# A change to a kernel

A Trainium2 kernel in Tile. Each change is traced through the code before it is run; then its result is given, and at the end why.

## The reference

~~~python
import numpy as np
def setup_inputs():
    batch, seq_len, d_model = (16, 2048, 256)
    return {'w': np.random.randn(d_model).astype(np.float32) * 0.1, 'u': np.random.randn(d_model).astype(np.float32), 'k': np.random.randn(batch, seq_len, d_model).astype(np.float32), 'v': np.random.randn(batch, seq_len, d_model).astype(np.float32)}
def reference(w: np.ndarray, u: np.ndarray, k: np.ndarray, v: np.ndarray) -> np.ndarray:
    batch, seq_len, d_model = k.shape
    output = np.zeros_like(v)
    for b in range(batch):
        aa = np.zeros(d_model, dtype=np.float32)
        bb = np.zeros(d_model, dtype=np.float32)
        pp = np.full(d_model, -1e+38, dtype=np.float32)
        for t in range(seq_len):
            kk = k[b, t, :].copy()
            vv = v[b, t, :].copy()
            ww = u + kk
            qq = np.maximum(pp, ww)
            e1 = np.exp(pp - qq)
            e2 = np.exp(ww - qq)
            output[b, t, :] = (e1 * aa + e2 * vv) / (e1 * bb + e2 + 1e-08)
            ww = pp - w + kk
            qq = np.maximum(ww, kk)
            e1 = np.exp(ww - qq)
            e2 = np.exp(kk - qq)
            aa = e1 * aa + e2 * vv
            bb = e1 * bb + e2
            pp = qq
    return output.astype(np.float32)
import numpy as _np_drawn
_drawn = setup_inputs
def setup_inputs():
    _np_drawn.random.seed(64133007)
    return _drawn()
~~~

## The kernel

This version passes the check below.

~~~python
from contextlib import ExitStack
import concourse.bass as bass
import concourse.tile as tile
from concourse import bass_utils, mybir
from concourse._compat import with_exitstack
F32 = mybir.dt.float32
F32R = mybir.dt.float32r
BF16 = mybir.dt.bfloat16
ALU = mybir.AluOpType
ACT = mybir.ActivationFunctionType
@with_exitstack
def kernel_body(
    ctx: ExitStack,
    tc: tile.TileContext,
    w: bass.AP,
    u: bass.AP,
    k: bass.AP,
    v: bass.AP,
    out: bass.AP,
):
    nc = tc.nc
    pinned = {}
    def K(ins):
        block, e, new = nc.cur_bb.bb, ins.ins.engine, []
        for i in reversed(block.instructions):
            if i.engine == e:
                new.append(i)
                if i.name == pinned.get(e):
                    break
        for a, b in zip(new[1:], new):
            tc.add_manual_dep(b, a.name, mybir.DependencyInfo(
                mybir.DependencyClass.NoSync, mybir.DependencyReason.DATA), reason="order")
        pinned[e] = new[0].name
        return ins
    PE, DVE, SC, POOL, SP = nc.tensor, nc.vector, nc.scalar, nc.gpsimd, nc.sync
    B, T, Dm = k.shape
    HS = 63
    TC = 2 * HS
    T0 = T % TC
    NST = T // TC
    D = 2 * Dm
    GB = T0
    NG = 3
    NH = NG * GB
    AHEAD = 4
    LAG = 10
    RS = 2.0 ** -43
    LNRS = 43 * 0.6931471805599453
    CAP = 68.0
    consts = ctx.enter_context(tc.tile_pool(name="consts", bufs=1))
    kpool = ctx.enter_context(tc.tile_pool(name="kpool", bufs=AHEAD))
    vpool = ctx.enter_context(tc.tile_pool(name="vpool", bufs=AHEAD))
    vbpool = ctx.enter_context(tc.tile_pool(name="vbpool", bufs=2))
    ezpool = ctx.enter_context(tc.tile_pool(name="ezpool", bufs=7))
    rpool = ctx.enter_context(tc.tile_pool(name="rpool", bufs=5))
    small = ctx.enter_context(tc.tile_pool(name="small", bufs=2))
    tiny = ctx.enter_context(tc.tile_pool(name="tiny", bufs=1))
    psd = ctx.enter_context(tc.tile_pool(name="psd", bufs=1, space=bass.MemoryType.PSUM))
    psn = ctx.enter_context(tc.tile_pool(name="psn", bufs=1, space=bass.MemoryType.PSUM))
    pst = ctx.enter_context(tc.tile_pool(name="pst", bufs=1, space=bass.MemoryType.PSUM))
    first_phase = ctx.enter_context(ExitStack())
    psx = first_phase.enter_context(tc.tile_pool(name="psx", bufs=1, space=bass.MemoryType.PSUM))
    pairs = []
    for c in range(NST):
        for p in range(4):
            if (c, p) == (0, 2):
                pairs += [(-1, 0), (-1, 1)]
            pairs.append((c, p))
    NP = len(pairs)
    kr_of, vr_of = {}, {}
    def is_head(n):
        return pairs[n][0] < 0
    def tiles_of(n):
        return 1 if pairs[n] == (-1, 1) else 2
    def head_view(x, g):
        b = 6 * g
        e = min(b + 6, B)
        return e - b, x[b:e, 0:T0, :].rearrange("n t d -> t n d")
    def load(n):
        kr = kpool.tile([128, 4, Dm], F32, tag="kr", name="kr")
        vr = vpool.tile([128, 4, Dm], F32, tag="vr", name="vr")
        kr_of[n], vr_of[n] = kr, vr
        c, p = pairs[n]
        if is_head(n):
            if p == 1:
                K(POOL.memset(kr[64:96, 0:2, :], 0.0))
                K(POOL.memset(vr[64:96, 0:2, :], 0.0))
            for t, x in ((kr, k), (vr, v)):
                for g in range(NG):
                    b = 6 * g + 4 * p
                    e = min(b + 2 * tiles_of(n), B)
                    if b < e:
                        K(SP.dma_start(out=t[g * GB:(g + 1) * GB, 0:e - b, :],
                                        in_=x[b:e, 0:T0, :].rearrange("n t d -> t n d")))
        else:
            t0 = T0 + c * TC
            r = min(128, T - t0)
            for t, x, eng in ((kr, k, SP if n <= AHEAD else POOL), (vr, v, SP if n else SC)):
                K(eng.dma_start(
                    out=t[0:r, :, :], in_=x[4 * p:4 * p + 4, t0:t0 + r, :].rearrange("n t d -> t n d")))
    crow = rpool.tile([128, 2, D], F32, tag="rd", name="crow").rearrange("p i (n d) -> p (i n) d", n=2)
    for r, x in ((96, w), (97, u)):
        K(SC.dma_start(out=crow[r:128:2, :, :], in_=bass.AP(
            tensor=x.tensor, offset=x.offset, ap=[[0, 16], [0, 4], list(x.ap[0])])))
    for n in range(2):
        load(n)
    K(SC.preload_act_table_set("natural_log_exp_and_others"))
    def matrix(name, dt, width=128):
        return consts.tile([128, width], dt, tag=name, name=name)
    GE, NE = ALU.is_ge, ALU.not_equal
    def select(ap, cmp, fill, base, cm, n, step):
        K(POOL.affine_select(out=ap, in_=ap, pattern=[[step, n]], compare_op=cmp,
                             fill=fill, base=base, channel_multiplier=cm))
    def fill(ap, value):
        K(DVE.memset(ap.bitcast(F32) if ap.dtype == F32R else ap, value))
    M1, I1, IO, IOh = [matrix(x, F32) for x in ("M1", "I1", "IO", "IOh")]
    cc = matrix("cc", F32, 8)
    K(POOL.memset(cc, 0.0))
    def unit(j, r):
        select(cc[:, j:j + 1], NE, 1.0, r, -1, 1, 0)
    unit(2, TC)
    unit(3, TC + 1)
    K(POOL.memset(M1, -1.0))
    select(M1, GE, 0.0, -1, -1, 128, 1)
    K(POOL.iota(IO[:, 0:TC], pattern=[[0, 2], [1, HS]], base=0, channel_multiplier=0,
                allow_small_or_imprecise_dtypes=True))
    K(POOL.memset(I1, 0.0))
    select(I1, NE, 1.0, 0, -1, 128, 1)
    K(POOL.memset(cc[:, 4:5], 0.5))
    select(cc[:, 4:5], GE, 0.0, -HS, 1, 1, 0)
    select(cc[:, 4:5], GE, 0.0, TC - 1, -1, 1, 0)
    def head_blocks(f):
        fill(f[0:GB, GB:NH], 0.0)
        fill(f[GB:2 * GB, 2 * GB:NH], 0.0)
    NLE, NLZ, NLEh, NLZh = [matrix(x, F32R) for x in ("NLE", "NLZ", "NLEh", "NLZh")]
    def step_matrices(E, Z, rows, N, io):
        cw, cu = cc[:, rows:rows + 1], cc[:, rows + 1:rows + 2]
        K(DVE.scalar_tensor_tensor(E[:, 0:N], io[:, 0:N], cw, M1[:, 0:N], ALU.mult, ALU.add))
        K(DVE.scalar_tensor_tensor(Z[:, 0:N], I1[:, 0:N], cu, E[:, 0:N], ALU.add, ALU.add))
        K(DVE.tensor_scalar(E[:, 0:N], E[:, 0:N], cw, None, ALU.add))
    for f in (NLE, NLZ):
        fill(f[:, TC:128], 0.0)
    step_matrices(NLE, NLZ, 2, TC, IO)
    for f in (NLE, NLZ):
        fill(f[0:HS, HS:TC], 0.0)
    K(DVE.tensor_single_scalar(NLE[96:128, TC:128], cc[96:128, 2:3].broadcast_to([32, 2]),
                               -0.5 * HS, op=ALU.mult))
    fill(NLE[0:HS, TC:TC + 1], 0.5)
    K(DVE.scalar_tensor_tensor(NLE[:, TC + 1:128], cc[:, 2:3], -0.5 * HS, cc[:, 4:5], ALU.mult, ALU.add))
    for n in range(2, AHEAD):
        load(n)
    kms = [consts.tile([128, 4, Dm], F32R, tag=f"km{j}", name=f"km{j}") for j in range(2)]
    for t in kms:
        K(SC.activation(t[96:128, :, :], crow[96:128, :, :], ACT.Copy))
    OHE, OHV, OHhE, OHhV = [matrix(x, BF16, 56) for x in ("OHE", "OHV", "OHhE", "OHhV")]
    def matrices_for_sums():
        for t, x in ((OHE, 8), (OHV, 24)):
            fill(t, 0.0)
            fill(t[0:HS, x:x + 1], 1.0)
            K(DVE.tensor_single_scalar(t[:, x + 8:x + 9], cc[:, 4:5], 2.0, op=ALU.mult))
        K(DVE.tensor_copy(OHE[:, 40:49:8], cc[:, 2:4]))
    def patterns_for_head():
        unit(0, NH)
        unit(1, NH + 1)
        K(POOL.iota(IOh[:, 0:NH], pattern=[[0, NG], [1, GB]], base=0, channel_multiplier=0,
                    allow_small_or_imprecise_dtypes=True))
        K(POOL.memset(OHhE, 0.0))
        K(POOL.memset(OHhV, 0.0))
        for g in range(NG):
            K(POOL.memset(OHhE[g * GB:(g + 1) * GB, 8 + 3 * g:9 + 3 * g], 1.0))
            K(POOL.memset(OHhV[g * GB:(g + 1) * GB, 24 + 3 * g:25 + 3 * g], 1.0))
            select(OHhE[:, 40 + 3 * g:41 + 3 * g], NE, 1.0, NH + g, -1, 1, 0)
    def matrices_for_head():
        step_matrices(NLEh, NLZh, 0, NH, IOh)
        for f in (NLEh, NLZh):
            head_blocks(f)
            fill(f[:, NH:128], 0.0)
        for g in range(NG):
            fill(NLEh[g * GB:(g + 1) * GB, NH + g:NH + g + 1], 0.5)
        K(DVE.tensor_single_scalar(NLEh[96:98, NH:NH + NG], cc[96:98, 0:1].broadcast_to([2, NG]),
                                   -0.5 * GB, op=ALU.mult))
    Id, IdN, Lh, LhN, Lf, LfN = [matrix(x, BF16) for x in ("Id", "IdN", "Lh", "LhN", "Lf", "LfN")]
    def matrices_for_outputs():
        K(DVE.tensor_copy(Id, I1))
        K(DVE.tensor_single_scalar(IdN, I1, RS, op=ALU.mult))
        for t, s in ((Lh, 1.0), (LhN, RS)):
            K(DVE.tensor_single_scalar(t, M1, -s, op=ALU.mult))
            head_blocks(t)
            fill(t[:, NH:128], 0.0)
    def more_matrices_for_outputs():
        Lx = matrix("Lx", F32)
        K(DVE.tensor_scalar(Lx, M1, -1.0, None, ALU.mult))
        fill(Lx[0:HS, HS:TC], 0.0)
        K(DVE.tensor_scalar(Lx[:, 0:HS], Lx[:, 0:HS], cc[:, 2:3], None, ALU.add))
        K(DVE.tensor_scalar(Lx[:, HS:TC], Lx[:, HS:TC], cc[:, 3:4], None, ALU.add))
        fill(Lx[:, TC:128], 0.0)
        K(DVE.tensor_copy(Lf, Lx))
        K(DVE.tensor_single_scalar(LfN, Lx, RS, op=ALU.mult))
    EZ, X_of, KM = {}, {}, {}
    def round_k(n):
        r = NH if is_head(n) else TC
        i = 2 * tiles_of(n)
        if is_head(n):
            KM[n] = rpool.tile([128, 2, D], F32, tag="rd", name="kmh").rearrange(
                "p i (n d) -> p (i n) d", n=2).bitcast(F32R)
            K(SC.activation(KM[n][96:98], crow[96:98], ACT.Copy))
        else:
            KM[n] = kms[n % 2]
        K(DVE.tensor_copy(KM[n][0:r, 0:i, :], kr_of.pop(n)[0:r, 0:i, :]))
    def logs(n):
        kr = NH + 2 if is_head(n) else 128
        X = psx.tile([128, 2, 2, D], F32, tag="X", name="X")
        km = KM.pop(n).rearrange("p (i n) d -> p i (n d)", i=2)
        for q, m in enumerate((NLEh, NLZh) if is_head(n) else (NLE, NLZ)):
            for i in range(tiles_of(n)):
                K(PE.matmul(X[:, q, i, :], m[0:kr, :], km[0:kr, i, :], start=True, stop=True))
        X_of[n] = X
    def ez_of(n):
        j = 2 * (n % 2)
        return EZ[n // 2][:, :, j:j + tiles_of(n), :]
    def exps(n):
        if n % 2 == 0:
            EZ[n // 2] = ezpool.tile([128, 4, 4, D], BF16, tag="ez", name="ez")
        i = tiles_of(n)
        K(SC.activation(ez_of(n)[:, 0:4:2], X_of.pop(n)[:, :, 0:i, :], ACT.Exp))
    VB = {}
    def cast_v(n):
        r = NH if is_head(n) else TC
        i = 2 * tiles_of(n)
        vb = vbpool.tile([128, 4, Dm], BF16, tag="vb", name="vb")
        K(DVE.tensor_copy(vb[0:r, 0:i, :], vr_of.pop(n)[0:r, 0:i, :]))
        VB[n] = vb
    def times_v(n):
        ez = ez_of(n)
        i = tiles_of(n)
        r = NH if is_head(n) else TC
        vb = VB.pop(n).rearrange("p (i n) d -> p i (n d)", i=2)
        K(DVE.tensor_mul(ez[0:r, 1:4:2], ez[0:r, 0:4:2],
                         vb[0:r, 0:i, :].unsqueeze(1).broadcast_to([r, 2, i, D])))
    TOT, SUMS = {}, {}
    def step_of(n):
        return pairs[n][0]
    def group_of(c, j):
        return 2 * j if c == 0 else 1 + 2 * c + j
    first_of, last_of = {}, {}
    for n, (c, p) in enumerate(pairs):
        first_of.setdefault(c, n)
        last_of[c] = n
    def sums(n):
        c = step_of(n)
        head = c < 0
        if n == first_of[c]:
            TOT[c] = psn.tile([128, D], F32, tag="num", name="num")[0:48] if head else pst.tile(
                [48, D], F32, tag="tot", name="tot")
        for i in range(tiles_of(n)):
            for q in range(2):
                x = 2 * pairs[n][1] + i
                m = ((OHE, OHV), (OHhE, OHhV))[head][q][:, 8 - x:56 - x]
                r = (NH + NG if head else 128) if q == 0 else (NH if head else TC)
                K(PE.matmul(TOT[c], m[0:r, :], ez_of(n)[0:r, q, i, :],
                            start=n == first_of[c] and i == 0 and q == 0,
                            stop=n == last_of[c] and i == tiles_of(n) - 1 and q == 1,
                            skip_group_check=True))
    st, AB = {}, {}
    def copy_sums(c):
        ts = small.tile([48, D], F32, tag="ts", name="ts")
        K(SC.activation(ts, TOT.pop(c), ACT.Copy))
        st[c, "ts"] = ts
    def turn_sums(c):
        ts = st.pop((c, "ts"))
        tt = bank("den", [128, 2, D])[:, 0]
        for d in range(4):
            K(PE.matmul(tt[:, 48 * d:48 * d + 48], ts[:, 128 * d:128 * d + 128], I1[0:48, 0:48],
                        start=d == 0, stop=d == 3, skip_group_check=True))
        st[c, "tt"] = tt
    def split_sums(c):
        tt = st.pop((c, "tt"))[:, 0:192].rearrange("p (k r) -> p r k", k=4)
        t = small.tile([128, 6, 32], F32, tag="tsum", name="tsum")
        K(DVE.tensor_copy(t.rearrange("p r (b k) -> p (r b) k", k=4), tt))
        st[c, "t"] = t
    def state_logs(c):
        lf = tiny.tile([128, 2, 32], F32, tag="lf", name="lf")
        H = 1 if c < 0 else 2
        K(SC.activation(lf[:, 0:H], st[c, "t"][:, 4:4 + H], ACT.Ln))
        st[c, "lf"] = lf
    def state_offsets(c):
        lf = st.pop((c, "lf"))
        S = small.tile([128, 3, 32], F32, tag="S", name="S")
        ex = tiny.tile([128, 4, 32], F32, tag="ex", name="ex")
        if c < 0:
            K(DVE.tensor_copy(S[:, 2, :], lf[:, 0, :]))
            K(DVE.scalar_tensor_tensor(ex[:, 2, :], S[:, 2, :], 0.0, lf[:, 0, :], ALU.max, ALU.subtract))
        else:
            K(DVE.tensor_copy(S[:, 0, :], st.pop((c - 1, "S"))[:, 2, :]))
            for h in range(2):
                K(DVE.scalar_tensor_tensor(S[:, h + 1, :], S[:, h, :], 0.0, lf[:, h, :], ALU.max, ALU.add))
            K(DVE.tensor_scalar(ex[:, 0:2, :], S[:, 1:3, :], -1.0, 0.0, ALU.mult, ALU.max))
            K(DVE.scalar_tensor_tensor(ex[:, 2:4, :], S[:, 1:3, :], 0.0, lf, ALU.max, ALU.subtract))
        st[c, "S"] = S
        st[c, "ex"] = ex
    def state_weights(c):
        g = tiny.tile([128, 4, 32], F32, tag="g", name="g")
        sl = slice(2, 3) if c < 0 else slice(0, 4)
        K(SC.activation(g[:, sl, :], st.pop((c, "ex"))[:, sl, :], ACT.Exp, scale=-2.0))
        st[c, "g"] = g
    def state_chain(c):
        g, t = st.pop((c, "g")), st.pop((c, "t"))[:, 0:4].rearrange("p (q h) x -> p q h x", q=2)
        nxt = small.tile([128, 2, 2, 32], F32, tag="AB", name="AB")
        if c < 0:
            K(DVE.tensor_mul(nxt[:, :, 0, :], t[:, :, 0, :], g[:, 2:3, :].broadcast_to([128, 2, 32])))
        else:
            cur = AB[c]
            tb = tiny.tile([128, 2, 2, 32], F32, tag="tb", name="tb")
            K(DVE.tensor_mul(tb, t, g[:, 2:4, :].unsqueeze(1).broadcast_to([128, 2, 2, 32])))
            for h in range(2):
                dst = cur[:, :, 1, :] if h == 0 else nxt[:, :, 0, :]
                da = tiny.tile([128, 2, 32], F32, tag=f"da{h}", name=f"da{h}")
                K(DVE.tensor_mul(da, cur[:, :, h, :], g[:, h:h + 1, :].broadcast_to([128, 2, 32])))
                K(DVE.tensor_add(dst, da, tb[:, :, h, :]))
        AB[c + 1] = nxt
    def inject_logs(c):
        y = tiny.tile([128, 2, 32], F32, tag="y", name="y")
        K(SC.activation(y, AB[c][:, 0], ACT.Ln, scale=RS))
        st[c, "y"] = y
    def inject_min(c):
        m = tiny.tile([128, 2, 32], F32, tag="m", name="m")
        K(DVE.tensor_scalar(m, st.pop((c, "y")), -0.5, 0.5 * (CAP - LNRS), ALU.mult, ALU.add))
        m2 = tiny.tile([128, 2, 32], F32, tag="m2", name="m2")
        K(DVE.scalar_tensor_tensor(m2, st[c, "S"][:, 0:2, :], 0.0, m, ALU.max, ALU.min))
        st[c, "m"] = m2
    def inject_weights(c):
        f = tiny.tile([128, 2, 32], F32, tag="phi", name="phi")
        K(SC.activation(f, st.pop((c, "m")), ACT.Exp, scale=2.0))
        st[c, "phi"] = f
    def carries(c):
        ab = tiny.tile([128, 2, 2, 2, 16], BF16, tag="ab16", name="ab16")
        cur, f = AB.pop(c), st.pop((c, "phi"))
        for h in range(2):
            K(DVE.tensor_mul(ab[:, h].rearrange("p j q x -> p q j x"),
                             cur[:, :, h, :].rearrange("p q (j x) -> p q j x", j=2),
                             f[:, h, :].rearrange("p (j x) -> p j x", j=2).unsqueeze(1).broadcast_to([128, 2, 2, 16])))
        st[c, "ab"] = ab
    def turn_carries(c):
        d = bank("den", [128, 2, D])[:, 0]
        K(PE.matmul(d[:, 0:128], st.pop((c, "ab")).rearrange("p h j q x -> p (h j q x)"), Id, start=True, stop=True))
        st[c, "d"] = d
    def inject(c):
        row = small.tile([128, 128], BF16, tag="row", name="row")
        K(DVE.tensor_copy(row, st.pop((c, "d"))[:, 0:128]))
        for j in range(2):
            for h in range(2):
                p = 64 * h + 32 * j
                K(SP.dma_start(out=EZ[group_of(c, j)][TC + h:TC + h + 1, 0:2, :, :].rearrange(
                                   "o q i (x c) -> o (q i x) c", c=128),
                               in_=row[p:p + 32, :]))
    DEN, RD, NUM = {}, {}, {}
    wide, turn = [], {"den": 0, "num": 0}
    def widen():
        first_phase.close()
        for name, bufs in (("den", 1), ("num", 2)):
            wide.append(ctx.enter_context(tc.tile_pool(name="wide" + name, bufs=bufs, space=bass.MemoryType.PSUM)))
    def bank(tag, shape):
        pools = [psd, wide[0]] if wide and tag == "den" else [psn, wide[1], wide[1]] if wide else [psd if tag == "den" else psn]
        turn[tag] += 1
        return pools[turn[tag] % len(pools)].tile(shape, F32, tag=tag, name=tag)
    def den(n):
        rl, ri = (NH, NH) if is_head(n) else (128, TC)
        d = bank("den", [128, 2, D])
        for m, r, q in (((Lh if is_head(n) else Lf), rl, 0), (Id, ri, 2)):
            for i in range(tiles_of(n)):
                K(PE.matmul(d[:, i, :], m[0:r, :], ez_of(n)[0:r, q, i, :], start=q == 0, stop=q == 2,
                            skip_group_check=True))
        DEN[n] = d
    def recip(n):
        r = NH if is_head(n) else TC
        i = tiles_of(n)
        rd = rpool.tile([128, 2, D], F32, tag="rd", name="rd")
        K(SC.activation(rd[0:r, 0:i, :], DEN.pop(n)[0:r, 0:i, :], ACT.Ln, scale=RS))
        K(SC.activation(rd[0:r, 0:i, :], rd[0:r, 0:i, :], ACT.Exp, scale=-1.0))
        RD[n] = rd
    def num(n, i):
        if i >= tiles_of(n):
            return
        rl, ri = (NH, NH) if is_head(n) else (128, TC)
        d = bank("num", [128, D])
        for m, r, q in (((LhN if is_head(n) else LfN), rl, 1), (IdN, ri, 3)):
            K(PE.matmul(d, m[0:r, :], ez_of(n)[0:r, q, i, :], start=q == 1, stop=q == 3,
                        skip_group_check=True))
        NUM[n, i] = d
    def mult(n, i):
        if i >= tiles_of(n):
            return
        r = NH if is_head(n) else TC
        K(DVE.tensor_mul(RD[n][0:r, i, :], NUM.pop((n, i))[0:r, :], RD[n][0:r, i, :]))
    def store(n):
        o = RD.pop(n).rearrange("p i (n d) -> p (i n) d", n=2)
        if n % 2 == 1:
            EZ.pop(n // 2)
        if is_head(n):
            for g in range(NG):
                b = 6 * g + 4 * pairs[n][1]
                e = min(b + 2 * tiles_of(n), B)
                if b < e:
                    K(POOL.dma_start(out=out[b:e, 0:T0, :].rearrange("n t d -> t n d"),
                                     in_=o[g * GB:(g + 1) * GB, 0:e - b, :]))
        else:
            c, p = pairs[n]
            t0 = T0 + c * TC
            K(POOL.dma_start(out=out[4 * p:4 * p + 4, t0:t0 + TC, :].rearrange("n t d -> t n d"),
                             in_=o[0:TC, :, :]))
    later = {}
    for c in range(-1, NST):
        s = last_of[c]
        work = [(s + 1, "sums", copy_sums), (s + 1, "last", turn_sums)]
        if c < 0:
            work += [(s + 2, "sums", split_sums), (s + 2, "act", state_logs), (s + 2, "last", state_offsets),
                     (s + 3, "exp", state_weights), (s + 3, "pool", state_chain)]
        else:
            work += [(s + 1, "last", split_sums), (s + 2, "first" if c else "exp", state_logs),
                     (s + 2, "sums", state_offsets), (s + 2, "sums", state_weights), (s + 2, "pool", state_chain),
                     (s + 2, "act", inject_logs), (s + 3, "first", inject_min), (s + 3, "exp", inject_weights),
                     (s + 3, "pool", carries), (s + 3, "last", turn_carries), (s + 3, "last", inject)]
        for slot, where, f in work:
            later.setdefault((slot, where), []).append((f, c))
    def small_work(n, where):
        for f, c in later.pop((n, where), []):
            f(c)
    for slot, where, f in ((0, "exp", matrices_for_sums), (1, "pool", matrices_for_head),
                           (4, "dve", matrices_for_outputs),
                           (5, "dve", more_matrices_for_outputs)):
        later.setdefault((slot, where), []).append((lambda c, f=f: f(), None))
    patterns_for_head()
    round_k(0)
    logs(0)
    cast_v(0)
    out_at = {n + (LAG - 4 if is_head(n) else LAG): n for n in range(NP)}
    for n in range(NP + LAG + 1):
        q, qp = out_at.get(n), out_at.get(n - 1)
        live, out_q, out_qp = n < NP, q is not None, qp is not None
        if n == NP:
            widen()
        if n + AHEAD < NP:
            load(n + AHEAD)
        small_work(n, "first")
        if live:
            exps(n)
        small_work(n, "exp")
        if 0 < n <= NP:
            sums(n - 1)
        if n + 1 < NP:
            round_k(n + 1)
        small_work(n, "sums")
        if out_qp:
            num(qp, 0)
            if not live:
                num(qp, 1)
        if out_q:
            den(q)
            recip(q)
        if out_qp:
            mult(qp, 0)
            if live:
                num(qp, 1)
        small_work(n, "pool")
        if live:
            times_v(n)
        if out_qp:
            mult(qp, 1)
            store(qp)
        if n + 1 < NP:
            logs(n + 1)
            cast_v(n + 1)
        small_work(n, "dve")
        small_work(n, "act")
        small_work(n, "last")
    assert not later
_INS = ['w', 'u', 'k', 'v']
_OUTS = [((16, 2048, 256), 'float32')]
def kernel(**inputs):
    import numpy as _np
    import concourse.bacc as _bacc
    import concourse.tile as _tile
    from concourse import mybir as _mybir
    from concourse.bass_utils import run_bass_kernel_spmd as _run
    nc = _bacc.Bacc("TRN2", target_bir_lowering=False, num_devices=1)
    arrays, args = {}, []
    for name in _INS:
        a = _np.ascontiguousarray(inputs[name])
        if a.dtype.kind in "iu":
            a = a.astype(_np.int64)
        arrays[f"in_{name}_dram"] = a
        args.append(nc.dram_tensor(f"in_{name}_dram", a.shape, _mybir.dt.from_np(a.dtype), kind="ExternalInput").ap())
    for i, (shape, dtype) in enumerate(_OUTS):
        dt = _mybir.dt.from_np(_np.dtype(dtype))
        args.append(nc.dram_tensor(f"out_{i}_dram", shape, dt, kind="ExternalOutput").ap())
    with _tile.TileContext(nc) as tc:
        kernel_body(tc, *args)
    r = _run(nc, [arrays], core_ids=[0])
    got = tuple(r.results[0][f"out_{i}_dram"] for i in range(len(_OUTS)))
    return got[0]
~~~

## The check

Each version is built for the chip and then run in the instruction-level simulator with its race detector on. The run must end, and the outputs must be finite and agree with the reference within bounds. A version can fail by a data race, a semaphore race, a deadlock, NaN or inf, wrong values, a read of memory that it has not written, or a refusal by the build. The simulator fills memory that was never written with NaN and refuses most reads of bytes that still belong to an earlier tile. Tile gives a tile its slot at its first write; tiles of one tag take their slots in the order in which the code first writes them, while other ready work may be reordered; a deadlock over slots is found when the kernel is built.

## Change 1, to the kernel above

~~~diff
--- before.py
+++ after.py
@@ -127,6 +127,7 @@
     K(POOL.memset(I1, 0.0))
     select(I1, NE, 1.0, 0, -1, 128, 1)
     K(POOL.memset(cc[:, 4:5], 0.5))
+    K(POOL.memset(cc[:, 5:6], CAP - LNRS))
     select(cc[:, 4:5], GE, 0.0, -HS, 1, 1, 0)
     select(cc[:, 4:5], GE, 0.0, TC - 1, -1, 1, 0)
     def head_blocks(f):
@@ -278,71 +279,69 @@
         t = small.tile([128, 6, 32], F32, tag="tsum", name="tsum")
         K(DVE.tensor_copy(t.rearrange("p r (b k) -> p (r b) k", k=4), tt))
         st[c, "t"] = t
+    S = consts.tile([128, 2 * NST + 1, 32], F32, tag="S", name="S")
     def state_logs(c):
+        if c < 0:
+            K(SC.activation(S[:, 0], st[c, "t"][:, 4], ACT.Ln))
+            return
         lf = tiny.tile([128, 2, 32], F32, tag="lf", name="lf")
-        H = 1 if c < 0 else 2
-        K(SC.activation(lf[:, 0:H], st[c, "t"][:, 4:4 + H], ACT.Ln))
+        K(SC.activation(lf, st[c, "t"][:, 4:6], ACT.Ln))
         st[c, "lf"] = lf
     def state_offsets(c):
         lf = st.pop((c, "lf"))
-        S = small.tile([128, 3, 32], F32, tag="S", name="S")
-        ex = tiny.tile([128, 4, 32], F32, tag="ex", name="ex")
+        for h in range(2):
+            i = 2 * c + h
+            K(DVE.scalar_tensor_tensor(S[:, i + 1], S[:, i], 0.0, lf[:, h], ALU.max, ALU.add))
+    def state_weights(c):
+        i = 2 * c
+        g = small.tile([128, 3, 32], F32, tag="g", name="g")
         if c < 0:
-            K(DVE.tensor_copy(S[:, 2, :], lf[:, 0, :]))
-            K(DVE.scalar_tensor_tensor(ex[:, 2, :], S[:, 2, :], 0.0, lf[:, 0, :], ALU.max, ALU.subtract))
+            K(SC.activation(g[:, 0], S[:, 0], ACT.Exp, scale=2.0))
         else:
-            K(DVE.tensor_copy(S[:, 0, :], st.pop((c - 1, "S"))[:, 2, :]))
-            for h in range(2):
-                K(DVE.scalar_tensor_tensor(S[:, h + 1, :], S[:, h, :], 0.0, lf[:, h, :], ALU.max, ALU.add))
-            K(DVE.tensor_scalar(ex[:, 0:2, :], S[:, 1:3, :], -1.0, 0.0, ALU.mult, ALU.max))
-            K(DVE.scalar_tensor_tensor(ex[:, 2:4, :], S[:, 1:3, :], 0.0, lf, ALU.max, ALU.subtract))
-        st[c, "S"] = S
-        st[c, "ex"] = ex
-    def state_weights(c):
-        g = tiny.tile([128, 4, 32], F32, tag="g", name="g")
-        sl = slice(2, 3) if c < 0 else slice(0, 4)
-        K(SC.activation(g[:, sl, :], st.pop((c, "ex"))[:, sl, :], ACT.Exp, scale=-2.0))
+            w = tiny.tile([128, 2, 32], F32, tag="w", name="w")
+            K(SC.activation(w, S[:, i:i + 2], ACT.Exp, scale=-2.0))
+            K(SC.activation(g, S[:, i:i + 3], ACT.Exp, scale=2.0))
+            st[c, "w"] = w
         st[c, "g"] = g
-    def state_chain(c):
-        g, t = st.pop((c, "g")), st.pop((c, "t"))[:, 0:4].rearrange("p (q h) x -> p q h x", q=2)
-        nxt = small.tile([128, 2, 2, 32], F32, tag="AB", name="AB")
-        if c < 0:
-            K(DVE.tensor_mul(nxt[:, :, 0, :], t[:, :, 0, :], g[:, 2:3, :].broadcast_to([128, 2, 32])))
-        else:
-            cur = AB[c]
-            tb = tiny.tile([128, 2, 2, 32], F32, tag="tb", name="tb")
-            K(DVE.tensor_mul(tb, t, g[:, 2:4, :].unsqueeze(1).broadcast_to([128, 2, 2, 32])))
-            for h in range(2):
-                dst = cur[:, :, 1, :] if h == 0 else nxt[:, :, 0, :]
-                da = tiny.tile([128, 2, 32], F32, tag=f"da{h}", name=f"da{h}")
-                K(DVE.tensor_mul(da, cur[:, :, h, :], g[:, h:h + 1, :].broadcast_to([128, 2, 32])))
-                K(DVE.tensor_add(dst, da, tb[:, :, h, :]))
-        AB[c + 1] = nxt
+    def by_two(x):
+        n = list(x.shape)
+        return x.unsqueeze(1).broadcast_to([n[0], 2] + n[1:])
+    def state_start(c):
+        AB[0] = small.tile([128, 2, 2, 32], F32, tag="AB", name="AB")
+        t = st.pop((c, "t"))[:, 0:4].rearrange("p (q h) x -> p q h x", q=2)
+        K(DVE.scalar_tensor_tensor(AB[0][:, :, 0], by_two(st.pop((c, "g"))[:, 0]), 1.0, t[:, :, 0],
+                                   ALU.min, ALU.mult))
+    def state_step(c, h):
+        if h == 0:
+            t = st.pop((c, "t"))[:, 0:4].rearrange("p (q h) x -> p q h x", q=2)
+            tb = small.tile([128, 2, 2, 32], F32, tag="tb", name="tb")
+            K(DVE.scalar_tensor_tensor(tb, by_two(st.pop((c, "w"))), 1.0, t, ALU.min, ALU.mult))
+            st[c, "tb"] = tb
+        cur = AB[c]
+        if h == 1:
+            AB[c + 1] = small.tile([128, 2, 2, 32], F32, tag="AB", name="AB")
+        da = tiny.tile([128, 2, 32], F32, tag=f"da{h}", name=f"da{h}")
+        K(DVE.tensor_add(da, cur[:, :, h], st[c, "tb"][:, :, h]))
+        K(DVE.scalar_tensor_tensor(cur[:, :, 1] if h == 0 else AB[c + 1][:, :, 0], by_two(st[c, "g"][:, h + 1]), 1.0,
+                                   da, ALU.min, ALU.mult))
     def inject_logs(c):
         y = tiny.tile([128, 2, 32], F32, tag="y", name="y")
         K(SC.activation(y, AB[c][:, 0], ACT.Ln, scale=RS))
         st[c, "y"] = y
-    def inject_min(c):
-        m = tiny.tile([128, 2, 32], F32, tag="m", name="m")
-        K(DVE.tensor_scalar(m, st.pop((c, "y")), -0.5, 0.5 * (CAP - LNRS), ALU.mult, ALU.add))
-        m2 = tiny.tile([128, 2, 32], F32, tag="m2", name="m2")
-        K(DVE.scalar_tensor_tensor(m2, st[c, "S"][:, 0:2, :], 0.0, m, ALU.max, ALU.min))
-        st[c, "m"] = m2
     def inject_weights(c):
         f = tiny.tile([128, 2, 32], F32, tag="phi", name="phi")
-        K(SC.activation(f, st.pop((c, "m")), ACT.Exp, scale=2.0))
+        K(SC.activation(f, st.pop((c, "y")), ACT.Exp, scale=-1.0, bias=cc[:, 5:6]))
         st[c, "phi"] = f
     def carries(c):
-        ab = tiny.tile([128, 2, 2, 2, 16], BF16, tag="ab16", name="ab16")
-        cur, f = AB.pop(c), st.pop((c, "phi"))
-        for h in range(2):
-            K(DVE.tensor_mul(ab[:, h].rearrange("p j q x -> p q j x"),
-                             cur[:, :, h, :].rearrange("p q (j x) -> p q j x", j=2),
-                             f[:, h, :].rearrange("p (j x) -> p j x", j=2).unsqueeze(1).broadcast_to([128, 2, 2, 16])))
+        ab = tiny.tile([128, 4, 2, 16], BF16, tag="ab16", name="ab16")
+        f, f2 = st.pop((c, "phi")), tiny.tile([128, 2, 32], F32, tag="phi2", name="phi2")
+        K(DVE.scalar_tensor_tensor(f2, st[c, "g"][:, 0:2], 1.0, f, ALU.max, ALU.min))
+        K(DVE.tensor_mul(ab, AB[c].rearrange("p q h (j x) -> p (h j) q x", j=2),
+                         f2.rearrange("p h (j x) -> p (h j) x", j=2).unsqueeze(2).broadcast_to([128, 4, 2, 16])))
         st[c, "ab"] = ab
     def turn_carries(c):
         d = bank("den", [128, 2, D])[:, 0]
-        K(PE.matmul(d[:, 0:128], st.pop((c, "ab")).rearrange("p h j q x -> p (h j q x)"), Id, start=True, stop=True))
+        K(PE.matmul(d[:, 0:128], st.pop((c, "ab")).rearrange("p m q x -> p (m q x)"), Id, start=True, stop=True))
         st[c, "d"] = d
     def inject(c):
         row = small.tile([128, 128], BF16, tag="row", name="row")
@@ -412,14 +411,17 @@
     for c in range(-1, NST):
         s = last_of[c]
         work = [(s + 1, "sums", copy_sums), (s + 1, "last", turn_sums)]
+        first, second = lambda c: state_step(c, 0), lambda c: state_step(c, 1)
         if c < 0:
-            work += [(s + 2, "sums", split_sums), (s + 2, "act", state_logs), (s + 2, "last", state_offsets),
-                     (s + 3, "exp", state_weights), (s + 3, "pool", state_chain)]
+            work += [(s + 2, "sums", split_sums), (s + 2, "act", state_logs),
+                     (s + 3, "exp", state_weights), (s + 3, "pool", state_start)]
         else:
             work += [(s + 1, "last", split_sums), (s + 2, "first" if c else "exp", state_logs),
-                     (s + 2, "sums", state_offsets), (s + 2, "sums", state_weights), (s + 2, "pool", state_chain),
-                     (s + 2, "act", inject_logs), (s + 3, "first", inject_min), (s + 3, "exp", inject_weights),
+                     (s + 2, "sums", state_offsets), (s + 2, "sums", state_weights), (s + 2, "pool", first),
+                     (s + 2, "act", inject_logs), (s + 3, "exp", inject_weights),
                      (s + 3, "pool", carries), (s + 3, "last", turn_carries), (s + 3, "last", inject)]
+            if c + 1 < NST:
+                work.append((s + 4 if c else s + 3, "pool", second))
         for slot, where, f in work:
             later.setdefault((slot, where), []).append((f, c))
     def small_work(n, where):
~~~

### Trace

1. The diff, hunk by hunk.
- Hunk 1: a GpSimd memset of `cc[:, 5:6]` to `CAP - LNRS`.
- Hunk 2a: `S` becomes one consts tile [128, 33, 32] fp32 (T=2048, TC=126, NST=16, T0=32). `state_logs(-1)` writes `S[:, 0]`; `state_offsets` writes `S[:, 2c+1]` and `S[:, 2c+2]`.
- Hunk 2b: `g` moves to `small` (2 slots) and holds exp(2S); a new tag `w` holds exp(-2S).
- Hunk 2c: `state_chain` splits into `state_start` and `state_step(c, h)`; `tb` moves to `small`.
- Hunk 2d: `inject_min` is gone; `inject_weights` takes the bias `cc[:, 5:6]`; `carries` clamps in `phi2` and writes `ab` [128, 4, 2, 16] in one multiply.
- Hunk 3: the second half-step moves to slot s+4 (s+3 for c=0) and is dropped for c=15.

2. Column 5 of `cc`. Do other users touch it? `step_matrices` reads columns 0–3, the selects act on columns 0–4. The memset covers all 128 partitions after `POOL.memset(cc, 0.0)`. The value is 68 − 29.8 = 38.2. A [128,1] fp32 bias pointer is a legal ScalarE operand.

3. Slots. `pairs` begins (0,0), (0,1), (−1,0), (−1,1), (0,2), (0,3), so `last_of[-1]`=3, `last_of[0]`=5, `last_of[c]`=5+4c, and c=15 gives 65.
- c=−1: `state_logs` at 5 "act", `state_weights` at 6 "exp", `state_start` at 6 "pool".
- c=0: `split_sums` at 6 "last", logs at 7 "exp", offsets and weights at 7 "sums", `first` at 7 "pool", `inject_logs` at 7 "act", then `carries` followed by `second` at 8 "pool".
- c=1: `first` at 11, `carries` at 12, `second` at 13. c=2: `first` at 15.
- c=14: `second` at 65. c=15: `first` at 67, `inject` at 68, inside the loop's 0..76.

`AB[c+1]` therefore exists before `first(c+1)` on every trip. Column `S[:, 2c]` comes from `state_logs(-1)` at 5 for c=0 and from `state_offsets(c-1)` afterwards. The highest index is 32, within 33 columns.

4. Slot cycles?
- `AB`, 2 slots: `AB[2]` is first written at 13 in the slot of `AB[0]`, whose last reader is `second(0)` at 8. Within `second(c)` the read tile and the written tile are in different slots.
- `g`, 2 slots: g(0) at 7 takes the free slot. g(1) at 11 follows g(−1), last read at 6. g(2) at 15 follows g(0), last read at 8.
- `tb`: tb(2) at 15 follows tb(0), last read at 8.
- `tsum`: t(−1) is now last read at 6 "pool", and t(1) is written at 10.
- The one-slot tags `w`, `da0`, `da1`, `phi`, `phi2` are each read within a slot of their write, four slots before the next write.

Each reuse waits only on instructions traced earlier, so the pinned order from `K` forms no cycle.

5. Unwritten reads. g(−1) has only column 0 written, and `state_start` reads only `[:, 0]`. `AB[c][:, :, 0]` comes from `state_start` or `second(c-1)`, and `cur[:, :, 1]` from `first(c)`. Both precede `inject_logs`, which reads `AB[c][:, 0]` for both h. `tb` is written whole before `da` reads it.

6. Algebra. Write M_i = max(S_i, 0), with S_{i+1} = M_i + lf.
- Old carry weight: exp(−2·max(−S_{i+1}, 0)) = min(exp(2S_{i+1}), 1), equal to the new clamp on `g[:, h + 1]`.
- Old weight on t: exp(−2(M_{i+1} − lf)). New: min(exp(−2S_i), 1)·min(exp(2S_{i+1}), 1) = exp(−2M_i + 2(S_{i+1} − M_{i+1})) = exp(2lf − 2M_{i+1}). These agree.
- Head: exp(−2(max(lf,0) − lf)) = min(exp(2lf), 1), as in `state_start`.
- Injection: old exp(2·min(M, −y/2 + 19.1)) = min(max(exp(2S), 1), exp(−y + 38.2)), which is `phi2`.
- Layout: `(h j) q x` flattens as the old `h j q x`, which is what `inject` expects with `p = 64 * h + 32 * j`.

On real numbers the two versions match.

7. Range of the exponentials. The old code clamped in log space: `ex` ≥ 0 under `scale=-2.0`, and `m2` capped before its Exp. The new code exponentiates first: `K(SC.activation(g, S[:, i:i + 3], ACT.Exp, scale=2.0))`. Can 2S pass 88.7, the fp32 limit of exp?

`lf` is the Ln of rows TC and TC+1 of the exponentiated tile. By `fill(NLE[0:HS, TC:TC + 1], 0.5)` and the −0.5·HS weight on the row holding w, lf = 0.5·(Σk − 63w) over a half-step of 63 tokens. So 2lf has drift −63w and spread √63 ≈ 7.9.

With w ~ 0.1·randn over 256 channels, many channels have w near −0.1, a drift of +6.3 per half-step. After 15 half-steps 2S is about 94, and after 32 about 200. A channel with w = −0.2 gains 12.6 per half-step and crosses 88.7 near c=3. The reference shows the same growth: `pp` gains `kk - w` per token and is clamped only from below.

exp(2S) thus exceeds fp32 in many lanes, and `g` holds +inf there. The Trainium skill, ScalarE activation tables: per-element evaluation and per-set limits, says that inputs above a threshold take a saturation cubic; the exact value written for exp there the Trainium skill does not say. The true value overflows fp32.

8. Do the infinities reach the output? Every reader of `g` clamps: min(inf, 1) = 1 in `state_step`, and min(max(inf, 1), f) = f in `carries`. No inf − inf or 0·inf follows from `g`.

For `w` = exp(−2S): S is at least lf. With w = 0.3, 2lf is about −19, with a tail to about −55, so exp stays finite. For `f`: A = AB lies in a moderate range, since each step adds fresh terms. With y = ln A − 29.8 the exponent is 68 − ln A, which passes 88.7 when A < e^-20.7. If A fell that low in a lane, the min with the finite `g` of that lane would remove it.

The output values should stay finite and right. Non-finite values still stand in SBUF, written by ScalarE and read by VectorE as a tensor input.

9. Operand legality. `by_two(w)` has shape [128, 2, 2, 32] with a zero step on q. It is `in0` of a `scalar_tensor_tensor` whose `in1` is `t`, a rearrangement of contiguous rows. The out `tb` and `t` are contiguous, but `in0` needs at least two free dims: (q step 0) and (h x merged, 64). The passing uses of this instruction have at most two free dims; the limit for this one the Trainium skill does not say. After merging, the pattern fits in two.

In `carries`, `p (h j) q x` merges h (step 32) and j (step 16, count 2) into one dim of step 16, which leaves three free dims, as the earlier `tensor_mul` calls had. All inputs start at partition 0.

10. Space. `S` adds 33·32·4 = 4224 bytes per partition, `g` 768, `tb` 1024, `w` and `phi2` 512. Removed are the old `S` 768, `ex` 512, `g` 512, `tb` 512, `m` and `m2` 512. Net growth is 6528 − 2816 = 3712 bytes.

Large pools: kpool 16384, vpool 16384, vbpool 4096, ezpool 7·16384 = 114688, rpool 20480, `kms` 8192, which make 180224. Nine fp32 matrices add 4608, six bf16 1536, four OH tiles 512, `cc` 32, `ts` 4096, `tsum` 1536, `AB` 1024, `row` 512, other tiny tiles about 1536. With the new 6528 the total is near 202100, about 10 KiB under the roughly 208 KiB usable.

11. Weighing. Slots, writes before reads, algebra and space close. A build refusal of the broadcast operand in step 9 is possible but unlikely. The overflow in step 7 is certain on every schedule, since the data fix it, and it first appears within the first few chunks. The clamps would clean the outputs, so a pass remains possible if only outputs are examined. The check counts inf on the way, so the forecast is a failure by inf in `g` from `state_weights`.

Verdict before the run: it produces NaN or inf (chance of passing: 30 in 100).

### Result

The version produced NaN or inf.

~~~text
NonfiniteError: dt.float32@S_170_set+64:[[1056, 128], [1, 96]]_acted has 11 nonfinite elements, 0.08951822916666666%
~~~

## Trying a fix

Step 7 found it. Offset 64 with row 1056 is `S[:, 2:5]`, so c=1; 11 of 128·96 results of the Exp into `g` overflow, which is 0.0895%. The Exp needs a capped copy of its input; the recurrence in `S` must stay uncapped.

~~~diff
--- before.py
+++ after.py
@@ -301,5 +301,7 @@
             w = tiny.tile([128, 2, 32], F32, tag="w", name="w")
             K(SC.activation(w, S[:, i:i + 2], ACT.Exp, scale=-2.0))
-            K(SC.activation(g, S[:, i:i + 3], ACT.Exp, scale=2.0))
+            gl = tiny.tile([128, 3, 32], F32, tag="gl", name="gl")
+            K(DVE.tensor_scalar(gl, S[:, i:i + 3], 40.0, None, ALU.min))
+            K(SC.activation(g, gl, ACT.Exp, scale=2.0))
             st[c, "w"] = w
         st[c, "g"] = g
~~~

Capped inputs keep `g` at or below exp(80). The minimum with 1 is unchanged; `carries` is unchanged while `f` stays below exp(80), which needs A above exp(-12). Fresh terms should keep A near exp(-5) or larger. The tile `gl` adds 384 bytes to about 202100, and its reuse follows program order. The remaining risk is a later overflow in `f` or `w` that this stop hid. Chance of passing: 89 in 100.

The patched version passed the check.

The patched version was not run on a chip, but its pass confirms that capping only the input of the Exp into `g` is enough for these inputs. It cures the fault by removing the overflow, and it keeps the change's design at the price of one more VectorE instruction and tile. The Exp into `w` and the one into `f` still have no cap; a wider input range would call for one there too. The estimated bound on A was not measured.

## Why change 1 failed

The deciding rule comes from the message: a nonfinite activation result stops the run even when a later instruction would clamp it. Before the change both arguments were bounded first: `ex` ≥ 0 went in with `scale=-2.0`, and `m2` was capped before its Exp.

Every reader of `g` applies `min`, so likely only the checker objects to the failing version. This was not run on a chip.

The trace in hindsight. Step 7 decided it. Its crossing near c=3 holds for the mean drift at w = −0.2; the tails reached the limit by c=1.

One detail of step 4 is false: "four slots before the next write". `da1` is written at slot 8 and next at 13, five slots apart.

Step 9 rested on a guess about operand dims; the build accepted them. Step 8's second suspicion, overflow in `f`, rested on estimated tails. The patched version keeps that line, and it did not fire on these inputs. Step 11's doubt is settled: an intermediate inf fails the check.

To carry over. When a change moves a clamp from before an `Exp` to after it, bound the argument over the whole recurrence, drift and spread together, against 88.7; a later `min` does not keep the intermediate tile finite.
